# A change to a kernel

A Trainium2 kernel in raw Bass. Each change is traced through the code before it is run; then its result is given, and at the end why.

## The inputs

From the reference program:

~~~python
D_MODEL = 1024
BATCH = 1
SEQ = 256
DEPTH = 2
CHUNK = 64
GDN_HEADS = 4
GDN_DK = 128
GDN_DV = 128
CONV_K = 4
GDN_QK = GDN_HEADS * GDN_DK
GDN_V = GDN_HEADS * GDN_DV
CONV_CH = 2 * GDN_QK + GDN_V
SWA_Q_HEADS = 8
SWA_KV_HEADS = 2
SWA_HEAD_DIM = 64
SWA_Q = SWA_Q_HEADS * SWA_HEAD_DIM
SWA_KV = SWA_KV_HEADS * SWA_HEAD_DIM
WINDOW = 128
WINDOW_CHUNKS = WINDOW // CHUNK
ROT_DIM = SWA_HEAD_DIM // 4
ROPE_THETA = 500000.0
D_FF = 3584
N_EXPERTS = 8
TOP_K = 2
EPS = 1e-6
IN_SPLITS = (GDN_QK, GDN_QK, GDN_V, GDN_V, GDN_HEADS, GDN_HEADS,
             SWA_Q, SWA_KV, SWA_KV, D_MODEL, D_MODEL)
IN_WIDTH = sum(IN_SPLITS)
kernel_name = "hybrid_gdn_swa_moe_block"
~~~

The reference program's inputs, by name, type and shape:

~~~text
x: float32 [1, 256, 1024]
c: float32 [1, 1024]
positions: int32 [1, 256]
ada_w: float32 [2, 1024, 6144]
ada_b: float32 [2, 6144]
norm_mix_w: float32 [2, 1024]
norm_ffn_w: float32 [2, 1024]
w_in: float32 [2, 1024, 4872]
conv_w: float32 [2, 4, 1536]
a_log: float32 [2, 4]
dt_bias: float32 [2, 4]
gdn_norm_w: float32 [2, 128]
sinks: float32 [2, 8]
w_a_out: float32 [2, 512, 1024]
w_b_out: float32 [2, 512, 1024]
w_mix_out: float32 [2, 1024, 1024]
ffn_w_gate: float32 [1, 1024, 3584]
ffn_w_up: float32 [1, 1024, 3584]
ffn_w_down: float32 [1, 3584, 1024]
router_w: float32 [1, 1024, 8]
router_b: float32 [1, 8]
moe_w_gate: float32 [1, 8, 1024, 3584]
moe_w_up: float32 [1, 8, 1024, 3584]
moe_w_down: float32 [1, 8, 3584, 1024]
final_norm_w: float32 [1024]
~~~

## The kernel

This version passes the check below. Parts that the changes do not touch are left out, as marked.

~~~python
import math
from contextlib import ExitStack
import numpy as np
import concourse.bass as bass
from concourse import mybir
F32 = mybir.dt.float32
F32R = mybir.dt.float32r
BF16 = mybir.dt.bfloat16
I32 = mybir.dt.int32
ALU = mybir.AluOpType
ACT = mybir.ActivationFunctionType
AX = mybir.AxisListType
P = 128
# ... lines 14 to 17 left out
def build_program(nc, x, c, positions, ada_w, ada_b, norm_mix_w, norm_ffn_w, w_in, conv_w, a_log,
# ... lines 19 to 22 left out
    L = ada_w.shape[0]
    KO = D // P
# ... lines 25 to 32 left out
    F = ffn_w_gate.shape[2]
    E = moe_w_gate.shape[1]
    FC = F // 512
# ... lines 36 to 43 left out
    RAWW = T + PAD
# ... lines 45 to 61 stand in the diff
            units.append((("wb", l, cc), True))
        for cc in range(2):
# ... lines 64 to 78 stand in the diff
    split_keys = [k for k, pe_ in units if pe_]
# ... lines 80 to 86 stand in the diff
        moe_units += [("g", fc, 0), ("g", fc, 1), ("u", fc, 0), ("u", fc, 1)]
        if fc > 0:
            moe_units += [("d", fc - 1, 0), ("d", fc - 1, 1)]
    moe_units += [("d", FC - 1, 0), ("d", FC - 1, 1)]
    mp = {k: n for n, k in enumerate(moe_units)}
# ... lines 92 to 95 left out
    def unit_dram(key):
        kind, l = key[0], key[1]
        if kind == "ada":
            q, kh = key[2:]
# ... lines 100 to 110 left out
        if kind == "mix":
            cc, kh = key[2:]
# ... lines 113 to 119 left out
    with ctx:
        def sb(name, shape, dt=F32, where=ctx):
            return where.enter_context(nc.sbuf_tensor(name, shape, dt))
        def sem(name):
# ... lines 124 to 131 stand in the diff
        ident = sb("ident", [P, P])
        ones = sb("ones", [P, P])
# ... lines 134 to 137 left out
        am0 = sb("am0", [P, P], BF16)
# ... lines 139 to 144 stand in the diff
        one_c = sb("one_c", [P, 1])
# ... lines 146 to 167 left out
        def wk(at, *shape):
            n = int(np.prod(shape))
            v = work[:, at:at + n]
            if len(shape) == 2:
                return v.rearrange("p (a b) -> p a b", a=shape[0])
            if len(shape) == 3:
                return v.rearrange("p (a b c) -> p a b c", a=shape[0], b=shape[1])
# ... lines 175 to 181 stand in the diff
        rw_raw = wk(14784, KO * E)
# ... lines 183 to 217 left out
        y_tmp = wk(11008, 4, T)
# ... lines 219 to 224 stand in the diff
        f_hi = [sb(f"f_hi{i}", [P, 2, T], F32R, gf) for i in range(2)]
# ... lines 226 to 238 stand in the diff
        e_xf = sb("e_xf", [P, KO, P], F32, ge)
        xg_hi = sb("xg_hi", [P, KO, P], F32R, ge)
        xg_lo = sb("xg_lo", [P, KO, P], F32R, ge)
        e_g = [sb(f"e_g{i}", [P, 512], F32, ge) for i in range(2)]
        e_h = [sb(f"e_h{i}", [P, 512], F32, ge) for i in range(2)]
        h_hi = [sb(f"h_hi{i}", [P, 4, P], F32R, ge) for i in range(2)]
        h_lo = [sb(f"h_lo{i}", [P, 4, P], F32R, ge) for i in range(2)]
        e_y = sb("e_y", [P, D], F32, ge)
        e_p = sb("e_p", [P, TB, P], F32, ge)
# ... lines 248 to 254 stand in the diff
        lg = sb("lg", [P, 12, TB, E], F32, ge)
        rsm = sb("rsm", [P, 24, E], F32, ge)
        slot_of = sb("slot_of", [P, TB, E + 4], F32, ge)
        wt_of = sb("wt_of", [P, TB, E + 4], F32, ge)
        cur = sb("cur", [P, 4, TB], F32, ge)
        metaf = sb("metaf", [P, 4], F32, ge)
        ge.close()
        landed = [sem(f"landed{i}") for i in range(RING)]
        taken = sem("taken")
# ... lines 264 to 276 left out
        small_hi = sem("small_hi")
# ... lines 278 to 283 stand in the diff
        rstd_s = sem("rstd_ready")
# ... lines 285 to 340 left out
        gate_s = sem("gates_ready")
# ... lines 342 to 344 left out
        xf_s = sem("channel_mixer_added")
# ... lines 346 to 355 left out
        fs_s = sem("ffn_silu")
        fh_s = sem("ffn_hidden")
# ... lines 358 to 369 left out
        xg_s = sem("xg_ready")
# ... lines 371 to 385 left out
        landed_at, level = [], [0] * RING
        for u, (key, _) in enumerate(units):
# ... lines 388 to 390 left out
        COL_AB, COL_C, COL_GN = P, P + L * 48, P + L * 48 + KO
# ... lines 392 to 402 left out
        def _(sp):
# ... lines 404 to 417 left out
            def load(u):
                key = units[u][0]
# ... lines 420 to 453 left out
            def expert_loads(item, e):
                for n, (kind, fc, half) in enumerate(moe_units):
                    sp.wait_ge(taken, U0 + n - RING + 1 + item * MU)
# ... lines 457 to 469 left out
            n_items = sp.value_load(meta[0:1, 0:1], min_val=E, max_val=E + 3)
# ... lines 471 to 479 left out
        def _(pool):
            n_chain = [0]
            def link(ins):
                n_chain[0] += 1
                ins.then_inc(pool_c, 1)
                pool.wait_ge(pool_c, n_chain[0])
            def keep(view, pattern, base, mult, op=ALU.is_ge, fill=0.0):
                link(pool.affine_select(out=view, in_=view, compare_op=op, fill=fill, base=base,
                                        pattern=pattern, channel_multiplier=mult))
# ... lines 489 to 494 stand in the diff
                               pattern=[[-1, P]], channel_multiplier=1).then_inc(consts, 1)
# ... lines 496 to 499 left out
            pool.tensor_copy(one_c[:], ones[:, 0:1]).then_inc(consts, 1)
# ... lines 501 to 506 left out
            for lev in range(7):
# ... lines 508 to 513 left out
                first = w if lev < 6 else 0
# ... lines 515 to 525 left out
            for l in range(L):
# ... lines 527 to 535 left out
                pool.tensor_tensor(x2, pr[2], pr[3], ALU.add).then_inc(rot_s, 1)
# ... lines 537 to 544 left out
        def _(act):
            n_chain = [0]
            def link(ins):
                n_chain[0] += 1
                ins.then_inc(act_c, 1)
                act.wait_ge(act_c, n_chain[0])
            done = [0]
            def hi(n, u_wait, ring_slot, buf, free):
                act.wait_ge(landed[ring_slot], u_wait)
                if free is not None:
                    act.wait_ge(split_used, free)
                act.copy(w_hi[buf][:], ring[:, ring_slot, :]).then_inc(hi_ready, 1)
            def ahead(key, by=1):
                upto = min(s_of[key] + by, S0 - 1)
# ... lines 559 to 569 stand in the diff
                                   ACT.Square, accum_out=stat[:, tb:tb + 1]).then_inc(ssq, 1)
# ... lines 571 to 573 left out
            def h_high(m, tmp):
                for kp in range(4):
                    act.wait_ge(hmod, 4 * m + kp + 1)
                    act.copy(hT_hi[:, 2 * kp:2 * kp + 2, :], tmp[:, 2 * kp:2 * kp + 2, :]).then_inc(h_hi_s, 1)
            act.wait_ge(cols_s, 1)
            act.activation(c_silu[:], cols[:, COL_C:COL_C + KO], ACT.Silu).then_inc(csil, 1)
            act.wait_ge(rope_pre, 1)
            act.activation(rope[:].rearrange("p t k e -> p (t k e)"), ang[:, 5, :], ACT.Sin).then_inc(rope_s, 1)
            act.copy(ba_hi[:].rearrange("p l k n -> p (l k n)"), ba_raw).then_inc(small_hi, 1)
            act.copy(rw_hi[:].rearrange("p k n -> p (k n)"), rw_raw).then_inc(small_hi, 1)
            for l in range(L):
                if l == 0:
# ... lines 586 to 593 stand in the diff
                    act.activation(qkv[:, 2 * j:2 * j + 2, :], cv[j % 2], ACT.Silu).then_inc(qkv_s, 1)
# ... lines 595 to 600 left out
                for j in range(6):
# ... lines 602 to 604 left out
                    act.copy(raw[j % 2][:, :, PAD:], ps[j % 2][:].rearrange("p (a b) -> p a b", a=2)).then_inc(raw_s, 1)
# ... lines 606 to 608 left out
                for j in (6, 7):
                    product(("qkvz", l, j))
                    act.activation(qkv[:, 2 * j:2 * j + 2, :].rearrange("p a b -> p (a b)"), ps[j % 2][:],
                                   ACT.Silu).then_inc(qkv_s, 1)
                product(("swq", l, 1))
# ... lines 614 to 620 stand in the diff
                    act.copy(a_v[:, tb, :], ps[tb][:, P:2 * P]).then_inc(sw_s, 1)
# ... lines 622 to 640 left out
                act.copy(a_kT, ps[2][:, 0:T]).then_inc(att_a, 1)
# ... lines 642 to 671 left out
                                   ACT.Exp).then_inc(exps_s, 1)
# ... lines 673 to 679 stand in the diff
                    act.copy(dst.rearrange("p h d -> p (h d)"), ps[2 + n][:]).then_inc(tok_s, 1)
                for j in range(5):
                    gate(j)
                for n in range(NCH):
                    rows = slice((n % 2) * CHUNK, (n % 2 + 1) * CHUNK)
                    if n < 3:
                        ahead(("gate", l, 5 + n), 0)
                    act.wait_ge(vn_ps, NCH * l + n + 1)
                    act.copy(v_new[rows].rearrange("p h d -> p (h d)"), ps[5][rows, :]).then_inc(vn_s, 1)
                    act.wait_ge(o_ps, NCH * l + n + 1)
                    act.copy(OT[:, :, n * CHUNK:(n + 1) * CHUNK],
# ... lines 691 to 696 stand in the diff
# ... lines 697 to 703 left out
                act.copy(oa_hi[:], OT).then_inc(oa_h, 1)
                for cc in range(2):
                    ahead(("wb", l, cc), 1)
                    act.wait_ge(yb_s, 4 * l + 3 + cc)
                    act.copy(hT_hi[:, 4 * cc:4 * cc + 4, :], y_sum[:, 4 * cc:4 * cc + 4, :]).then_inc(y_hi_s, 1)
                ahead(("mix", l, 1, 1), 1)
                act.wait_ge(mix_s, 4 * (l + 1))
                if l == 0:
                    ahead(("fg", 0), 1)
# ... lines 713 to 733 stand in the diff
# ... lines 734 to 737 left out
            act.copy(xg_hi[:], e_xf[:]).then_inc(xgh_s, 1)
            act.copy(stat[:, 9:10], one_c[:]).then_inc(ms_s, 1)
            act.wait_ge(route_s, 1)
            n_items = act.value_load(meta[0:1, 0:1], min_val=E, max_val=E + 3)
            def copy_y(i):
                act.wait_ge(cb_ps, 4 * i + 1)
                act.wait_ge(split_used, S0 + MU * i)
                for n in range(2):
                    act.copy(e_y[:, n * 512:(n + 1) * 512], ps[6 + n][:]).then_inc(y_c, 1)
            with act.Fori(0, n_items) as i:
                def split(p):
                    act.wait_ge(landed[p % RING],
                                16 * (MU // RING) * i + (level[p % RING] + 16 * (p // RING + 1)))
                    act.wait_ge(split_used, MU * i + (S0 + p - NS_MOE + 1))
                    act.copy(w_hi[p % NS_MOE][:], ring[:, p % RING, :]).then_inc(hi_ready, 1)
# ... lines 753 to 755 left out
                for p, (kind, fc, half) in enumerate(moe_units):
                    if p + 2 < MU:
                        split(p + 2)
                    if kind == "g" and half == 1:
                        act.wait_ge(split_used, MU * i + (S0 + p + 1))
                        act.wait_ge(mh_s, FC * i + max(fc, 1))
                        act.activation(e_g[fc % 2][:], ps[2 * (fc % 2)][:], ACT.Silu).then_inc(ms_s, 1)
                    f = turned_after.get(p)
                    if f is not None:
                        act.wait_ge(mt_ps, FC * i + (f + 2))
                        act.wait_ge(split_used, MU * i + (S0 + (mp[("d", f - 2, 1)] + 1 if f >= 2 else 0)))
                        act.copy(h_hi[f % 2][:].rearrange("p a b -> p (a b)"), ps[4][:]).then_inc(mhh_s, 1)
                    if (kind, fc, half) == ("d", FC - 2, 1):
                        act.wait_ge(ga_s, 2 * i + 4)
                        act.wait_ge(split_used, MU * i + (S0 + mp[("u", FC - 1, 1)] + 1))
                        act.copy(xg_hi[:], e_xf[:]).then_inc(xgh_s, 1)
            copy_y(n_items)
            act.wait_ge(xf_s, 2)
            norm(4, e_tmp)
        @block.tensor
        def _(pe):
# ... lines 777 to 780 left out
            def by_channel(o, wh, wl, xh, xl, start, stop):
                pe.matmul(o, wh, xh, start=start, stop=False)
                pe.matmul(o, wh, xl, start=False, stop=False)
# ... lines 784 to 792 stand in the diff
                pe.wait_ge(xn_s, 2 * m + 2)
                for kp in range(4):
                    for k in range(2):
                        for tb in range(TB):
                            ins = pe.transpose(ps[4 + kp][:, k * T + tb * P:k * T + (tb + 1) * P],
                                               xn[:, tb, (2 * kp + k) * P:(2 * kp + k + 1) * P], ident[:])
                    ins.then_inc(xnT, 1)
            def two_blocks(key, bank):
                wh, wl = parts(key, KO)
                for t in range(2):
                    for ko in range(KO):
                        ins = by_channel(ps[bank][:, t * T:(t + 1) * T], wh[:, ko, t * P:(t + 1) * P],
                                         wl[:, ko, t * P:(t + 1) * P], hT_hi[:, ko, :], hT_lo[:, ko, :],
                                         ko == 0, ko == KO - 1)
                ins.then_inc(split_used, 1)
            def gate_row(n, dg, banks):
                pe.wait_ge(gtd_s, n)
                for k in range(2):
                    ins = pe.matmul(ps[banks[k]][:], ones[:],
                                    dg[:, 4 * k:4 * k + 4, :].rearrange("p a b -> p (a b)"), start=True, stop=True)
                ins.then_inc(gt_ps, 1)
            pe.wait_ge(consts, 1)
            pe.wait_ge(setup_in, SETUP_IN)
# ... lines 816 to 833 stand in the diff
# ... lines 834 to 838 left out
# ... lines 839 to 845 stand in the diff
                    two_blocks(("qkvz", l, j), j % 2)
# ... lines 847 to 849 left out
                for kh in range(2):
# ... lines 851 to 950 left out
                for n in range(4):
                    src = (vT, kT)[n // 2]
                    for h in range(H):
# ... lines 954 to 959 stand in the diff
                        if lev > 1:
                            pe.wait_ge(xx_s, 10 * l + 2 * (lev - 2) + tb + 1)
                        for h in range(H):
                            n = tb * H + h
# ... lines 964 to 972 stand in the diff
                            n = tb * H + h
                            if lev < 5:
# ... lines 975 to 980 left out
                for n in range(NCH):
# ... lines 982 to 1007 left out
                    if n < NCH - 1:
                        for h in range(H):
# ... lines 1010 to 1017 stand in the diff
                                    start=True, stop=True)
                ins.then_inc(on_ps, 1)
                pe.wait_ge(gate_s, 8 * (l + 1))
                for br, (xh, xl, ready) in enumerate(((oa_hi, oa_lo, oa_s), (ob_hi, ob_lo, att_d))):
                    pe.wait_ge(ready, (l + 1) * (NATT_D if br else 1))
                    for cc in range(2):
# ... lines 1024 to 1026 left out
                        for t in range(4):
                            bank = ps[4 * br + 2 * cc + t // 2]
# ... lines 1029 to 1035 left out
                for cc in range(2):
                    for kh in range(2):
                        wh, wl = parts(("mix", l, cc, kh), 4)
                        pe.wait_ge(y_s, 2 * l + kh + 1)
# ... lines 1040 to 1045 left out
                if l == 0:
                    turn_x(1, f_xn)
                    pe.wait_ge(h_s, 8)
                    def f_down(i):
                        wh, wl = parts(("fd", i), 2)
                        pe.wait_ge(fhl_s, i + 1)
                        for tb in range(TB):
                            for hf in range(2):
                                for ft in range(2):
                                    cs = slice(hf * 512, (hf + 1) * 512)
                                    ins = by_token(ps[4 + 2 * tb + hf][:], f_hi[i % 2][:, ft, tokens(tb)],
                                                   f_lo[i % 2][:, ft, tokens(tb)], wh[:, ft, cs], wl[:, ft, cs],
# ... lines 1058 to 1073 stand in the diff
                for ko in range(KO):
# ... lines 1075 to 1078 left out
            pe.matmul(ps[3][:, 0:P], ones[:], upper[:], start=True, stop=True).then_inc(logit_ps, 1)
# ... lines 1080 to 1082 left out
            pe.matmul(ps[5][:, E:2 * E], ones[:], sel[0], start=True, stop=False).then_inc(cb_ps, 1)
            pe.matmul(ps[5][:, E:2 * E], upper[:], sel[1], start=False, stop=True)
            pe.matmul(ps[5][:, 2 * E:3 * E], ones[:], sel[0], start=True, stop=False)
            pe.matmul(ps[5][:, 2 * E:3 * E], ones[:], sel[1], start=False, stop=True).then_inc(pos_ps, 1)
            pe.wait_ge(route_s, 1)
            n_items = pe.value_load(meta[0:1, 0:1], min_val=E, max_val=E + 3)
# ... lines 1089 to 1108 left out
            with pe.Fori(0, n_items) as i:
                for p, (kind, fc, half) in enumerate(moe_units):
                    b = p % NS_MOE
                    pe.wait_ge(taken, MU * i + (U0 + p + 1))
                    if kind in "gu":
                        if p == 0:
                            pe.wait_ge(xg_s, i + 1)
                        if half == 0:
                            pe.wait_ge(ms_s if kind == "g" else mh_s, FC * i + max(fc, 1))
                        wh, wl = (w[b][:].rearrange("p (k n) -> p k n", k=4) for w in (w_hi, w_lo))
                        bank = ps[2 * (fc % 2) + (kind == "u")]
# ... lines 1120 to 1123 left out
                    else:
                        if half == 0:
                            pe.wait_ge(mhl_s, FC * i + (fc + 2))
# ... lines 1127 to 1140 left out
                    if f is not None:
                        pe.wait_ge(mh_s, FC * i + (f + 2))
                        pe.wait_ge(mhl_s, FC * i + (f + 1))
# ... lines 1144 to 1156 left out
                    if p == mp[("g", 4, 1)]:
# ... lines 1158 to 1164 stand in the diff
            def mark(ins):
# ... lines 1166 to 1168 left out
            def link(ins):
                dve.wait_ge(dve_c, mark(ins))
            def f32(t):
                return t.bitcast(F32)
# ... lines 1173 to 1175 left out
            def take(u):
                key = units[u][0]
# ... lines 1178 to 1190 stand in the diff
                    if kh == 0 and kk == 0:
                        ins = dve.tensor_scalar(acc, w[:, kk, :], ck, None, ALU.mult)
                    else:
                        ins = dve.scalar_tensor_tensor(acc, w[:, kk, :], ck, acc, ALU.mult, ALU.add)
                    if kk < 3:
                        link(ins)
                    else:
                        ins.then_inc(taken, 1)
            def take_upto(u):
                while done[0] <= u:
                    take(done[0])
                    done[0] += 1
            def ahead(key, by=1):
                take_upto(u_of[split_keys[min(s_of[key] + by, S0 - 1)]])
            def product(key, by=1):
                ahead(key, by)
                dve.wait_ge(split_used, s_of[key] + 1)
# ... lines 1208 to 1232 left out
            def gate_diag(n, l, v, dg):
                dve.tensor_tensor(dg, wide(ident[:], [P, KO, P], 1),
                                  wide(adac[:, l, v * KO:(v + 1) * KO], [P, KO, P], 2), ALU.mult).then_inc(gtd_s, 1)
            def gate_copy(n, gt, banks):
                dve.wait_ge(gt_ps, n)
                for k in range(2):
                    ins = dve.tensor_copy(gt[:, k * 512:(k + 1) * 512], ps[banks[k]][:])
                link(ins)
            dve.wait_ge(prm_t, 1)
            dve.tensor_copy(cols[:], ps[0][:, 0:2 * P]).then_inc(cols_s, 1)
# ... lines 1243 to 1266 left out
                              f32(ba_hi[:]).rearrange("p l k n -> p (l k n)"), ALU.subtract).then_inc(small_lo, 1)
# ... lines 1268 to 1279 stand in the diff
                dve.wait_ge(h_s, 8 * l + 4)
# ... lines 1281 to 1288 left out
                for j in range(6):
# ... lines 1290 to 1294 left out
                    for tap in range(CTAPS):
                        for t in range(2):
# ... lines 1297 to 1300 left out
                            else:
                                dve.wait_ge(dve_c, at[t])
                                ins = dve.scalar_tensor_tensor(cv[j % 2][:, t, :], src, cols[:, cc:cc + 1],
                                                               cv[j % 2][:, t, :], ALU.mult, ALU.add)
                            if tap == CTAPS - 1 and t == 1:
# ... lines 1306 to 1312 stand in the diff
                dve.wait_ge(beta_e, l + 1)
                link(dve.tensor_scalar(gb[:, 0], gb[:, 0], 1.0, None, ALU.add))
                dve.reciprocal(gb[:, 1], gb[:, 0])
                link(dve.scalar_tensor_tensor(gb[:, 2], gb[:, 2], 0.0, gb[:, 4], ALU.max, ALU.add))
# ... lines 1317 to 1327 left out
                for tb in range(TB):
                    keys, per = P * (tb + 1), 4 // (tb + 1)
                    am = (am0, am1)[tb]
                    for n in range(NQH // per):
                        t = T_SCORE[tb] + n
                        dve.wait_ge(att_ps, NTASK * l + t + 1)
                        dve.scalar_tensor_tensor(a_s[:, n * per:(n + 1) * per, 0:keys],
                                                 ps[t % 4][:].rearrange("p (h k) -> p h k", h=per), float(DH) ** -0.5,
                                                 wide(am[:], [P, per, keys], 1), ALU.mult, ALU.add).then_inc(att_d, 1)
                    dve.wait_ge(att_d, NATT_D * l + (2, 8)[tb])
                    link(dve.tensor_reduce(smax[:, 0, :], a_s[:, :, 0:keys], AX.X, ALU.max))
# ... lines 1339 to 1344 stand in the diff
                    dve.tensor_tensor(a_s[:, :, 0:keys], a_s[:, :, 0:keys],
# ... lines 1346 to 1368 left out
                dve.tensor_tensor(kT, kT, ED, ALU.mult)
# ... lines 1370 to 1375 stand in the diff
                                            ps[6 + tb][:].rearrange("p (h c) -> p h c", h=H),
                                            wide(lev_mask[:, 0, :], [P, H, P], 1), ALU.mult)
                link(ins)
                eye = wide(ident[:], [P, TB * H, P], 1)
# ... lines 1380 to 1382 left out
                for lev in range(1, 6):
                    ahead(("gate", l, lev - 1), 1)
                    for tb in range(TB):
                        heads = slice(tb * H, (tb + 1) * H)
                        dve.wait_ge(u_ps, 10 * l + 2 * (lev - 1) + tb + 1)
                        if lev > 1:
                            dve.wait_ge(xu_ps, 10 * l + 2 * (lev - 2) + tb + 1)
                        dve.tensor_tensor(U[:, heads, :], ps[4 + tb][:].rearrange("p (h c) -> p h c", h=H),
                                          wide(lev_mask[:, lev, :], [P, H, P], 1), ALU.mult).then_inc(u_s, 1)
                    for tb in range(TB):
                        heads = slice(tb * H, (tb + 1) * H)
                        dve.wait_ge(xu_ps, 10 * l + 2 * (lev - 1) + tb + 1)
# ... lines 1395 to 1400 left out
                for n in range(NCH):
# ... lines 1402 to 1408 left out
                    if n < NCH - 1:
# ... lines 1410 to 1413 left out
                        else:
                            dve.wait_ge(st_s, 3 * l + n)
                            for h in range(H):
# ... lines 1417 to 1422 stand in the diff
                link(dve.scalar_tensor_tensor(OT, OT, gn, o_r, ALU.mult, ALU.mult))
# ... lines 1424 to 1426 left out
                dve.wait_ge(gate_s, 8 * (l + 1))
                for br in range(2):
                    for cc in range(2):
                        product((("wa", "wb")[br], l, cc), 1)
                        for n in range(2):
                            got = ps[4 * br + 2 * cc + n][:].rearrange("p (a b) -> p a b", a=2)
                            gate = gate_sb[:, 8 * br + 4 * cc + 2 * n:8 * br + 4 * cc + 2 * n + 2, :]
# ... lines 1434 to 1450 left out
                for cc in range(2):
# ... lines 1452 to 1456 left out
                    for tb in range(TB):
                        dve.tensor_tensor(xs[:, tb, cs], xs[:, tb, cs], m_xt[:, tb, :], ALU.add).then_inc(mix_s, 1)
                dve.wait_ge(mix_s, 4 * (l + 1))
                if l == 0:
# ... lines 1461 to 1478 stand in the diff
                            ins = dve.tensor_tensor(f_xn[:, tb, cs], ps[4 + 2 * tb + hf][:], f_gt[:, cs], ALU.mult)
                            if hf == 1:
                                link(ins)
                        ins = dve.tensor_tensor(xs[:, tb, :], xs[:, tb, :], f_xn[:, tb, :], ALU.add)
                        if tb == TB - 1:
                            ins.then_inc(xf_s, 1)
                    dve.wait_ge(xf_s, 1)
# ... lines 1486 to 1504 left out
            dve.tensor_tensor(lg[:, 6], lg[:, 2], lg[:, 4], ALU.add).then_inc(sel_s, 1)
# ... lines 1506 to 1573 left out
            n_items = dve.value_load(meta[0:1, 0:1], min_val=E, max_val=E + 3)
            with dve.Fori(0, n_items) as i:
                def low(p):
                    dve.wait_ge(hi_ready, MU * i + (S0 + p + 1))
                    dve.tensor_tensor(w_lo[p % NS_MOE][:], ring[:, p % RING, :], f32(w_hi[p % NS_MOE][:]),
                                      ALU.subtract).then_inc(taken, 1)
                low(0)
                low(1)
                for p, (kind, fc, half) in enumerate(moe_units):
# ... lines 1583 to 1591 left out
                    if kind == "u" and half == 1:
                        dve.wait_ge(ms_s, FC * i + (fc + 2))
                        dve.wait_ge(split_used, MU * i + (S0 + p + 1))
                        dve.wait_ge(mt_ps, FC * i + max(fc, 1))
# ... lines 1596 to 1598 left out
                    if f is not None:
                        dve.wait_ge(mhh_s, FC * i + (f + 1))
# ... lines 1601 to 1610 left out
                    if (kind, fc, half) == ("d", FC - 2, 1):
# ... lines 1612 to 1618 stand in the diff
            dve.tensor_tensor(xs[:], xs[:], e_acc[:], ALU.add).then_inc(xf_s, 1)
            dve.wait_ge(xf_s, 2)
# ... lines 1621 to 1630 left out
def kernel(**inputs):
# ... lines 1632 to 1635 left out
    for name in INPUTS:
        a = np.ascontiguousarray(inputs[name])
        arrays[f"in_{name}_dram"] = a
        args.append(nc.dram_tensor(f"in_{name}_dram", a.shape, mybir.dt.from_np(a.dtype),
                                   kind="ExternalInput").ap())
    shape = tuple(inputs["x"].shape)
    args.append(nc.dram_tensor("out_dram", shape, F32, kind="ExternalOutput").ap())
# ... lines 1643 to 1645 left out
~~~

## The check

Each version is built for the chip and then run in the instruction-level simulator with its race detector on. The run must end, and the outputs must be finite and agree with the reference within bounds. A version can fail by a data race, a semaphore race, a deadlock, NaN or inf, wrong values, a read of memory that it has not written, or a refusal by the build. The simulator fills memory that was never written with NaN and refuses most reads of bytes that still belong to an earlier tile.

## Change 1, to the kernel above

~~~diff
--- before.py
+++ after.py
@@ -45,17 +45,26 @@
     RING = 6
     UW = 2048
     units = []
-    for q in range(12):
+    NQ, NQA = 12, 4
+    for q in range(NQA):
         for kh in range(2):
             units.append((("ada", 0, q, kh), False))
+    ada0 = [("ada", 0, q, kh) for q in range(NQA, NQ) for kh in range(2)]
+    def ada_units(n):
+        for _ in range(n):
+            units.append((ada0.pop(0), False))
     def mixer_units(l):
         for j in range(8):
             units.append((("qkvz", l, j), True))
         for kh in range(2):
             units.append((("swq", l, kh), True))
         units.append((("swkv", l), True))
+        if l == 0:
+            ada_units(5)
         for j in range(8):
             units.append((("gate", l, j), True))
+            if l == 0:
+                ada_units(1 if j < 5 else 2)
         for cc in range(2):
             units.append((("wa", l, cc), True))
         for cc in range(2):
@@ -64,15 +73,16 @@
             for kh in range(2):
                 units.append((("mix", l, cc, kh), True))
     mixer_units(0)
-    ada1 = [("ada", 1, q, kh) for q in range(12) for kh in range(2)]
+    ada1 = [("ada", 1, q, kh) for q in range(NQ) for kh in range(2)]
     for i in range(2 * FC):
         units.append((("fg", i), True))
+        if ada1:
+            units.append((ada1.pop(0), False))
         units.append((("fu", i), True))
+        if ada1:
+            units.append((ada1.pop(0), False))
         if i > 0:
             units.append((("fd", i - 1), True))
-        for _ in range(2):
-            if ada1:
-                units.append((ada1.pop(0), False))
     units.append((("fd", 2 * FC - 1), True))
     mixer_units(1)
     u_of = {k: n for n, (k, _) in enumerate(units)}
@@ -80,7 +90,16 @@
     s_of = {k: n for n, k in enumerate(split_keys)}
     U0, S0 = len(units), len(split_keys)
     MU = 6 * FC
-    NS_PRE, NS_MOE = 2, 3
+    NS_MIX, NS_FFN, NS_MOE = 2, 3, 3
+    buf_of, free_at, last_in, n_ffn = [], [], {}, 0
+    for s, k in enumerate(split_keys):
+        if k[0] in ("fg", "fu", "fd"):
+            b, n_ffn = n_ffn % NS_FFN, n_ffn + 1
+        else:
+            b = s % NS_MIX
+        buf_of.append(b)
+        free_at.append(last_in[b] + 1 if b in last_in else None)
+        last_in[b] = s
     assert not ada1 and U0 % RING == 0 and MU % RING == 0 and S0 % NS_MOE == 0 and MU % NS_MOE == 0
     moe_units = []
     for fc in range(FC):
@@ -124,8 +143,8 @@
             return ctx.enter_context(nc.semaphore(name))
         ps = [ctx.enter_context(nc.psum_tensor(f"bank{b}", [P, 512], F32)) for b in range(8)]
         ring = sb("ring", [P, RING, UW])
-        w_hi = [sb(f"w_hi{i}", [P, UW], F32R) for i in range(NS_PRE)]
-        w_lo = [sb(f"w_lo{i}", [P, UW], F32R) for i in range(NS_PRE)]
+        w_hi = [sb(f"w_hi{i}", [P, UW], F32R) for i in range(NS_MIX)]
+        w_lo = [sb(f"w_lo{i}", [P, UW], F32R) for i in range(NS_MIX)]
         xs = sb("xs", [P, TB, D])
         hT_hi = sb("hT_hi", [P, KO, T], F32R)
         hT_lo = sb("hT_lo", [P, KO, T], F32R)
@@ -139,6 +158,9 @@
         am1 = sb("am1", [P, 2 * P], BF16)
         cols = sb("cols", [P, 2 * P])
         c_silu = sb("c_silu", [P, KO])
+        ada_acc = sb("ada_acc", [P, 2, 512])
+        ada_rows = sb("ada_rows", [P, 512])
+        pick = sb("pick", [P, 2 * NQ - 1])
         adac = sb("adac", [P, L, 48])
         wsc = sb("wsc", [P, KO])
         eps_c = sb("eps_c", [P, 1])
@@ -175,7 +197,6 @@
             return v
         m_xn = wk(0, TB, D)
         m_tmp = wk(4096, KO, T)
-        m_acc = wk(8192, 12, 512)
         prm_a = wk(14400, P)
         prm_b = wk(14528, P)
         ba_raw = wk(14656, L * KO * 8)
@@ -219,6 +240,8 @@
         m_gt = wk(2048, D)
         m_dg = wk(3072, KO, P)
         m_xt = wk(13056, 2, 512)
+        w_hi.append(sb("w_hi2", [P, UW], F32R))
+        w_lo.append(sb("w_lo2", [P, UW], F32R))
         gf = ExitStack()
         f_xn = sb("f_xn", [P, TB, D], F32, gf)
         f_tmp = sb("f_tmp", [P, KO, T], F32, gf)
@@ -226,13 +249,10 @@
         f_lo = [sb(f"f_lo{i}", [P, 2, T], F32R, gf) for i in range(2)]
         f_g = [sb(f"f_g{i}", [P, 2, T], F32, gf) for i in range(2)]
         f_h = sb("f_h", [P, 2, T], F32, gf)
-        f_acc = sb("f_acc", [P, 12, 512], F32, gf)
         f_gt = sb("f_gt", [P, D], F32, gf)
         f_dg = sb("f_dg", [P, KO, P], F32, gf)
         gf.close()
         ge = ExitStack()
-        w_hi.append(sb("w_hi2", [P, UW], F32R, ge))
-        w_lo.append(sb("w_lo2", [P, UW], F32R, ge))
         e_xn = sb("e_xn", [P, TB, D], F32, ge)
         e_tmp = sb("e_tmp", [P, KO, T], F32, ge)
         e_acc = sb("e_acc", [P, TB, D], F32, ge)
@@ -248,7 +268,6 @@
         e_pw = sb("e_pw", [P, TB, P], F32, ge)
         e_pwT = sb("e_pwT", [P, T], F32, ge)
         e_gt = sb("e_gt", [P, D], F32, ge)
-        e_dg = sb("e_dg", [P, KO, P], F32, ge)
         fw_row = sb("fw_row", [P, D], F32, ge)
         upper = sb("upper", [P, P], F32, ge)
         slots = sb("slots", [P, P], F32, ge)
@@ -278,6 +297,9 @@
         small_lo = sem("small_lo")
         rope_pre = sem("rope_angles")
         rope_s = sem("rope_ready")
+        ada_used = sem("ada_acc_used")
+        ada_sum = sem("ada_rows_in_psum")
+        ada_row = sem("ada_rows_ready")
         ada_ps = sem("ada_cols_in_psum")
         ada_s = sem("ada_cols_ready")
         ssq = sem("square_sums")
@@ -489,6 +511,8 @@
             pool.memset(prm_b, 0.0).then_inc(zeroed, 1)
             pool.memset(eps_c[:], EPS)
             pool.memset(one_c[:], 1.0)
+            link(pool.memset(pick[:], 0.0))
+            pool.memset(pick[:, NQ - 1:NQ], 1.0)
             link(pool.memset(ones[:], 1.0))
             link(pool.memset(ident[:], 0.0))
             pool.affine_select(out=ident[:], in_=ident[:], compare_op=ALU.not_equal, fill=1.0, base=0,
@@ -559,11 +583,14 @@
                 while done[0] <= upto:
                     s = done[0]
                     u = u_of[split_keys[s]]
-                    hi(s, landed_at[u], u % RING, s % NS_PRE, s - NS_PRE + 1 if s >= NS_PRE else None)
+                    hi(s, landed_at[u], u % RING, buf_of[s], free_at[s])
                     done[0] += 1
             def product(key, by=1):
                 ahead(key, by)
                 act.wait_ge(split_used, s_of[key] + 1)
+            def ada_copy(n, bank):
+                act.wait_ge(ada_sum, n)
+                act.copy(ada_rows[0:NQ, :], ps[bank][0:NQ, :]).then_inc(ada_row, 1)
             def norm(m, tmp):
                 for tb in range(TB):
                     act.activation(tmp[:, tb * 4:(tb + 1) * 4, :].rearrange("p a b -> p (a b)"), xs[:, tb, :],
@@ -586,8 +613,9 @@
                     act.wait_ge(x_in, 16)
                 else:
                     act.wait_ge(xf_s, 1)
-                    act.wait_ge(ada_ps, l + 1)
                 norm(2 * l, m_tmp)
+                if l == 0:
+                    ada_copy(1, 0)
                 h_high(2 * l, m_tmp)
                 def silu_of(j):
                     act.wait_ge(conv_s, 6 * l + j + 1)
@@ -614,7 +642,7 @@
                 for tb in range(TB):
                     act.copy(a_qk[:, tb, 0:NQH, :].rearrange("p (j g) d -> p g j d", g=G),
                              ps[2 + tb][:].rearrange("p (g j d) -> p g j d", g=G, j=J)).then_inc(sw_s, 1)
-                product(("swkv", l))
+                product(("swkv", l), 0)
                 for tb in range(TB):
                     act.copy(a_qk[:, tb, NQH:NQH + G, :],
                              ps[tb][:, 0:P].rearrange("p (g d) -> p g d", g=G)).then_inc(sw_s, 1)
@@ -673,7 +701,8 @@
                 def gate(j):
                     product(("gate", l, j))
                     act.activation(gate_sb[:, 2 * j:2 * j + 2, :].rearrange("p a b -> p (a b)"),
-                                   ps[j % 2][:], ACT.Sigmoid).then_inc(gate_s, 1)
+                                   ps[0][:], ACT.Sigmoid).then_inc(gate_s, 1)
+                ahead(("gate", l, 0), 1)
                 for n in range(4):
                     act.wait_ge(tok_ps, 4 * l + n + 1)
                     dst = (v_tok, k_tok)[n // 2][:, n % 2]
@@ -691,6 +720,8 @@
                              ps[7][:, 0:H * CHUNK].rearrange("p (h c) -> p h c", h=H)).then_inc(o_s, 1)
                     if n < 3:
                         gate(5 + n)
+                if l == 0:
+                    ada_copy(2, 1)
                 ahead(("wa", l, 1), 0)
                 act.wait_ge(o_s, NCH * (l + 1))
                 act.activation(o_sq, OT, ACT.Square).then_inc(osq_s, 1)
@@ -713,21 +744,22 @@
                     norm(1, f_tmp)
                     h_high(1, f_tmp)
                     def f_silu(i):
-                        product(("fg", i))
+                        product(("fg", i), 2)
                         if i >= 2:
                             act.wait_ge(fh_s, i - 1)
-                        act.activation(f_g[i % 2][:].rearrange("p a b -> p (a b)"), ps[2 * (i % 2)][:],
+                        act.activation(f_g[i % 2][:].rearrange("p a b -> p (a b)"), ps[0][:],
                                        ACT.Silu).then_inc(fs_s, 1)
                     def f_high(i):
                         if i >= 2:
-                            ahead(("fd", i - 2), 1)
                             act.wait_ge(split_used, s_of[("fd", i - 2)] + 1)
                         act.wait_ge(fh_s, i + 1)
                         act.copy(f_hi[i % 2][:], f_h[:]).then_inc(fhh_s, 1)
                     for i in range(2 * FC):
                         f_silu(i)
-                        ahead(("fu", i), 1)
+                        ahead(("fu", i), 2)
                         f_high(i)
+                        if i == NQ:
+                            ada_copy(3, 3)
                     ahead(("qkvz", 1, 0), 0)
             act.wait_ge(mix_s, 4 * L)
             norm(3, e_tmp)
@@ -784,9 +816,19 @@
                 return pe.matmul(o, wl, xh, start=False, stop=stop)
             def parts(key, k):
                 pe.wait_ge(taken, u_of[key] + 1)
-                b = s_of[key] % NS_PRE
+                b = buf_of[s_of[key]]
                 return (w_hi[b][:].rearrange("p (k n) -> p k n", k=k),
                         w_lo[b][:].rearrange("p (k n) -> p k n", k=k))
+            def ada_piece(l, q, bank, first, last):
+                pe.wait_ge(taken, u_of[("ada", l, q, 1)] + 1)
+                pe.matmul(ps[bank][0:NQ, :], pick[:, NQ - 1 - q:2 * NQ - 1 - q], ada_acc[:, (NQ * l + q) % 2, :],
+                          start=first, stop=last).then_inc(ada_sum if last else ada_used, 1)
+            def ada_turn(n, bank):
+                pe.wait_ge(ada_row, n)
+                for t in range(4):
+                    ins = pe.transpose(ps[bank][:, NQ * t:NQ * (t + 1)], ada_rows[0:NQ, t * P:(t + 1) * P],
+                                       ident[0:NQ, 0:NQ])
+                ins.then_inc(ada_ps, 1)
             def tokens(tb):
                 return slice(tb * P, (tb + 1) * P)
             def turn_x(m, xn):
@@ -816,18 +858,11 @@
             pe.transpose(ps[0][:, 0:P], prm_a, ident[:])
             pe.transpose(ps[0][:, P:2 * P], prm_b, ident[:]).then_inc(prm_t, 1)
             for l in range(L):
-                if l == 1:
-                    pe.wait_ge(fh_s, 2 * FC)
-                    pe.wait_ge(xf_s, 1)
-                else:
+                if l == 0:
                     pe.wait_ge(cols_s, 1)
-                acc = m_acc if l == 0 else f_acc
-                for q in range(12):
-                    pe.wait_ge(taken, u_of[("ada", l, q, 1)] + 1)
-                    for t in range(4):
-                        ins = pe.matmul(ps[0][:, 4 * q + t:4 * q + t + 1], acc[:, q, t * P:(t + 1) * P],
-                                        ones[:, 0:1], start=True, stop=True)
-                ins.then_inc(ada_ps, 1)
+                    for q in range(NQA):
+                        ada_piece(0, q, 0, q == 0, q == NQA - 1)
+                    ada_turn(1, 0)
                 turn_x(2 * l, m_xn)
                 pe.wait_ge(h_s, 4 * (2 * l) + 4)
                 pe.wait_ge(small_lo, 2)
@@ -839,7 +874,8 @@
                 def l2(j):
                     pe.wait_ge(sq_s, 4 * l + j + 1)
                     pe.matmul(ps[4 + j][:], ones[:], sq[j % 2], start=True, stop=True).then_inc(l2_ps, 1)
-                pe.wait_ge(ada_s, l + 1)
+                if l == 0:
+                    pe.wait_ge(ada_s, 1)
                 for j in range(8):
                     if j >= 2:
                         pe.wait_ge(raw_s, 6 * l + min(j - 1, 6))
@@ -954,6 +990,9 @@
                         ins = pe.transpose(ps[2 + n][:, h * P:(h + 1) * P], src[:, h, tokens(n % 2)], ident[:])
                     ins.then_inc(tok_ps, 1)
                 pe.wait_ge(tok_s, 4 * (l + 1))
+                if l == 0:
+                    for q in (4, 5):
+                        ada_piece(0, q, 1, q == 4, False)
                 pe.wait_ge(inv0, l + 1)
                 for lev in range(1, 6):
                     for tb in range(TB):
@@ -964,9 +1003,11 @@
                             ins = pe.matmul(ps[4 + tb][:, h * P:(h + 1) * P], LT[:, n, :], X[:, n, :],
                                             start=True, stop=True)
                         ins.then_inc(u_ps, 1)
-                    if lev > 2:
-                        pe.wait_ge(gate_s, 8 * l + lev - 2)
-                    two_blocks(("gate", l, lev - 1), (lev - 1) % 2)
+                    if lev > 1:
+                        pe.wait_ge(gate_s, 8 * l + lev - 1)
+                    two_blocks(("gate", l, lev - 1), 0)
+                    if l == 0 and lev in (2, 4):
+                        ada_piece(0, 5 + lev // 2, 1, False, False)
                     for tb in range(TB):
                         pe.wait_ge(u_s, 10 * l + 2 * (lev - 1) + tb + 1)
                         for h in range(H):
@@ -1010,8 +1051,13 @@
                             ins = pe.matmul(ps[6][:, h * P:(h + 1) * P], k_tok[rows, tb, h, :], v_new[rows, h, :],
                                             start=True, stop=True)
                         ins.then_inc(su_ps, 1)
-                        pe.wait_ge(gate_s, 8 * l + 4 + n)
-                        two_blocks(("gate", l, 5 + n), (5 + n) % 2)
+                        pe.wait_ge(gate_s, 8 * l + 5 + n)
+                        two_blocks(("gate", l, 5 + n), 0)
+                        if l == 0:
+                            ada_piece(0, 8 + n, 1, False, False)
+                if l == 0:
+                    ada_piece(0, 11, 1, False, True)
+                    ada_turn(2, 1)
                 pe.wait_ge(osq_s, l + 1)
                 for n in range(2):
                     ins = pe.matmul(ps[4 + n][:], ones[:], o_sq[:, 2 * n:2 * n + 2, :].rearrange("p a b -> p (a b)"),
@@ -1058,16 +1104,20 @@
                                                    i == 0 and ft == 0, i == 2 * FC - 1 and ft == 1)
                         ins.then_inc(split_used, 1)
                     for i in range(2 * FC):
-                        if i >= 2:
-                            pe.wait_ge(fs_s, i - 1)
-                        two_blocks(("fg", i), 2 * (i % 2))
-                        if i >= 2:
-                            pe.wait_ge(fh_s, i - 1)
-                        two_blocks(("fu", i), 2 * (i % 2) + 1)
+                        if i:
+                            pe.wait_ge(fs_s, i)
+                        two_blocks(("fg", i), 0)
+                        if i:
+                            pe.wait_ge(fh_s, i)
+                        two_blocks(("fu", i), 1)
                         if i:
                             f_down(i - 1)
+                        if i < NQ:
+                            ada_piece(1, i, 3, i == 0, i == NQ - 1)
+                        if i == NQ:
+                            ada_turn(3, 3)
                     f_down(2 * FC - 1)
-                    gate_row(2, f_dg, (0, 1))
+                    gate_row(2, f_dg, (2, 3))
             turn_x(3, e_xn)
             pe.wait_ge(h_s, 16)
             for tb in range(TB):
@@ -1158,7 +1208,7 @@
                         gather(1, 2 * i + 3)
             for k in range(4):
                 combine(n_items, k)
-            gate_row(4, e_dg, (0, 1))
+            gate_row(4, e_xf, (0, 1))
         @block.vector
         def _(dve):
             n_chain = [0]
@@ -1178,13 +1228,21 @@
                 if key[0] != "ada":
                     s = s_of[key]
                     dve.wait_ge(hi_ready, s + 1)
-                    dve.tensor_tensor(w_lo[s % NS_PRE][:], ring[:, u % RING, :], f32(w_hi[s % NS_PRE][:]),
+                    dve.tensor_tensor(w_lo[buf_of[s]][:], ring[:, u % RING, :], f32(w_hi[buf_of[s]][:]),
                                       ALU.subtract).then_inc(taken, 1)
                     return
                 l, q, kh = key[1:]
-                acc = (m_acc if l == 0 else f_acc)[:, q, :]
+                n = NQ * l + q
+                acc = ada_acc[:, n % 2, :]
                 dve.wait_ge(landed[u % RING], landed_at[u])
-                dve.wait_ge(taken, u)
+                if kh == 0 and n >= 2:
+                    dve.wait_ge(ada_used, n - 1 - (n - 2 >= NQA - 1) - (n - 2 >= NQ - 1))
+                    if n - 2 == NQA - 1:
+                        dve.wait_ge(ada_sum, 1)
+                    if n - 2 == NQ - 1:
+                        dve.wait_ge(ada_sum, 2)
+                if kh == 1:
+                    dve.wait_ge(taken, u_of[("ada", l, q, 0)] + 1)
                 w = ring[:, u % RING, :].rearrange("p (k n) -> p k n", k=4)
                 for kk in range(4):
                     ck = c_silu[:, 4 * kh + kk:4 * kh + kk + 1]
@@ -1268,12 +1326,17 @@
             dve.tensor_tensor(rw_lo[:].rearrange("p k n -> p (k n)"), rw_raw,
                               f32(rw_hi[:]).rearrange("p k n -> p (k n)"), ALU.subtract).then_inc(small_lo, 1)
             dve.wait_ge(csil, 1)
-            take_upto(u_of[("ada", 0, 11, 1)])
+            def ada_columns(n, l, bank, q0, q1):
+                dve.wait_ge(ada_ps, n)
+                dve.tensor_tensor(adac[:, l, 4 * q0:4 * q1].rearrange("p (q t) -> p q t", t=4),
+                                  ps[bank][:, 0:48].rearrange("p (t q) -> p q t", t=4)[:, q0:q1],
+                                  cols[:, COL_AB + 48 * l + 4 * q0:COL_AB + 48 * l + 4 * q1]
+                                  .rearrange("p (q t) -> p q t", t=4), ALU.add).then_inc(ada_s, 1)
+            take_upto(u_of[("ada", 0, NQA - 1, 1)])
             for l in range(L):
-                dve.wait_ge(ada_ps, l + 1)
-                dve.tensor_tensor(adac[:, l, :], ps[0][:, 0:48], cols[:, COL_AB + 48 * l:COL_AB + 48 * (l + 1)],
-                                  ALU.add).then_inc(ada_s, 1)
-                dve.wait_ge(ada_s, l + 1)
+                if l == 0:
+                    ada_columns(1, 0, 0, 0, NQA)
+                    dve.wait_ge(ada_s, 1)
                 norm(2 * l, m_xn)
                 modulate(2 * l, m_tmp)
                 ahead(("qkvz", l, 0), 1)
@@ -1306,7 +1369,7 @@
                                 ins.then_inc(conv_s, 1)
                             else:
                                 at[t] = mark(ins)
-                ahead(("swkv", l), 1)
+                ahead(("swkv", l), 0)
                 dve.wait_ge(rinv_s, l + 1)
                 dve.scalar_tensor_tensor(qT, qT, float(DK) ** -0.5, rinv[:, 0:4, :], ALU.mult, ALU.mult)
                 dve.tensor_tensor(kT, kT, rinv[:, 4:8, :], ALU.mult).then_inc(qkn_s, 1)
@@ -1339,6 +1402,8 @@
                     link(dve.tensor_tensor(smax[:, 1, :], smax[:, 0, :], sink_rows[:, l, :], ALU.max))
                     dve.tensor_tensor(smax[:, 3, :], sink_rows[:, l, :], smax[:, 1, :], ALU.subtract)
                     dve.tensor_scalar(smax[:, 0, :], smax[:, 1, :], -1.0, None, ALU.mult).then_inc(mx_s, 1)
+                    if l == 0:
+                        take_upto(u_of[("ada", 0, 4 + tb, 1)])
                     dve.wait_ge(pe_s, TB * l + tb + 1)
                     link(dve.tensor_tensor(smax[:, 1, :], smax[:, 2, :], smax[:, 3, :], ALU.add))
                     link(dve.reciprocal(smax[:, 2, :], smax[:, 1, :]))
@@ -1370,6 +1435,7 @@
                 dve.tensor_tensor(KB, KB, EG, ALU.mult)
                 dve.tensor_copy(egl[:], EG.rearrange("p h (n c) -> p h n c", c=CHUNK)[:, :, :, CHUNK - 1])
                 dve.tensor_tensor(qT, qT, EG, ALU.mult).then_inc(kgb_s, 1)
+                ahead(("gate", l, 0), 0)
                 dve.wait_ge(l0_ps, l + 1)
                 for tb in range(TB):
                     ins = dve.tensor_tensor(U[:, tb * H:(tb + 1) * H, :],
@@ -1417,6 +1483,10 @@
                                 ins = dve.scalar_tensor_tensor(state[:, h, :], state[:, h, :], egl[:, h, n:n + 1],
                                                                ps[6][:, h * P:(h + 1) * P], ALU.mult, ALU.add)
                             ins.then_inc(st_s, 1)
+                if l == 0:
+                    take_upto(u_of[("ada", 0, NQ - 1, 1)])
+                    ada_columns(2, 0, 1, NQA, NQ)
+                    dve.wait_ge(ada_s, 2)
                 ahead(("wa", l, 1), 0)
                 dve.wait_ge(on_s, l + 1)
                 gn = cols[:, COL_GN + l:COL_GN + l + 1]
@@ -1461,18 +1531,21 @@
                     norm(1, f_xn)
                     modulate(1, f_tmp)
                     for i in range(2 * FC):
-                        ahead(("fg", i), 1)
+                        ahead(("fg", i), 2)
                         dve.wait_ge(fs_s, i + 1)
-                        product(("fu", i), 1)
+                        product(("fu", i), 2)
                         if i:
                             dve.wait_ge(fhh_s, i)
                         dve.tensor_tensor(f_h[:].rearrange("p a b -> p (a b)"), f_g[i % 2][:].rearrange("p a b -> p (a b)"),
-                                          ps[2 * (i % 2) + 1][:], ALU.mult).then_inc(fh_s, 1)
+                                          ps[1][:], ALU.mult).then_inc(fh_s, 1)
                         dve.wait_ge(fhh_s, i + 1)
                         dve.tensor_tensor(f_lo[i % 2][:], f_h[:], f32(f_hi[i % 2][:]), ALU.subtract).then_inc(fhl_s, 1)
-                    gate_diag(2, 0, 5, f_dg[:])
+                        if i == NQ:
+                            ada_columns(3, 1, 3, 0, NQ)
+                            dve.wait_ge(ada_s, 3)
+                            gate_diag(2, 0, 5, f_dg[:])
                     product(("fd", 2 * FC - 1), 1)
-                    gate_copy(2, f_gt, (0, 1))
+                    gate_copy(2, f_gt, (2, 3))
                     for tb in range(TB):
                         for hf in range(2):
                             cs = slice(hf * 512, (hf + 1) * 512)
@@ -1612,7 +1685,8 @@
                         gathered_low(i + 2)
             for k in range(4):
                 combined(n_items, k)
-            gate_diag(4, 1, 5, e_dg[:])
+            dve.wait_ge(xg_s, n_items + 1)
+            gate_diag(4, 1, 5, e_xf[:])
             gate_copy(4, e_gt, (0, 1))
             dve.wait_ge(cb_s, 4 * n_items + 5)
             link(dve.tensor_tensor(e_acc[:], e_acc[:], wide(e_gt[:], [P, TB, D], 1), ALU.mult))
~~~

### Trace

1. Hunks in order.
- Units: layer-0 ada pieces q0–3 come first, q4–11 after swkv and among the gates. Layer-1 pieces sit one after each `fg` and `fu`.
- `buf_of`/`free_at`: two split buffers for the mixer, three for the FFN.
- Buffers: `ada_acc` [P,2,512], `ada_rows`, `pick` added; `m_acc`, `f_acc`, `e_dg` removed; `w_hi2`/`w_lo2` leave `ge` for `ctx`, ahead of `gf`.
- Semaphores `ada_used`, `ada_sum`, `ada_row`; Pool fills `pick`.
- ACT: `ada_copy`, split look-ahead, gates from bank 0, `f_silu` from bank 0.
- PE: `ada_piece`, `ada_turn` in banks 0, 1, 3; waits dropped at l=1; gates to bank 0, fg/fu to banks 0/1, gate row 2 to banks 2/3, gate row 4 from `e_xf`.
- DVE: new waits in `take`, `ada_columns`, moved takes, `gate_diag` moved.

2. Arithmetic of the pieces. `pick` is zero but for column 11. `pick[:, 11-q:23-q]` has width 12 with its one at local column q, so the product puts the partition sum of piece q in row q and adds zero elsewhere. `ada_turn` puts block t in columns 12t..12t+11, and the `"p (t q) -> p q t"` view writes `adac` column 4q+t, as before. Bank 0 takes q0–3, bank 1 q4–11, bank 3 all twelve of layer 1. Each start flag is on the first piece and each stop on the last. Operands are fp32, output is 12 by 512 in one bank, and the transposes use a 12 by 12 identity. Legal.

3. Is `pick` written before use? Its zero memset is linked, then the one is stored; the later linked memsets and the `affine_select` with `consts` follow on Pool, and PE waits `consts` 1. This is the pattern by which `eps_c` is published. Closed.

4. Does the reuse count of `ada_acc` hold? Piece n overwrites slot n%2, needing piece m=n-2 finished. Non-last pieces raise `ada_used`, and the last ones (3, 11, 23) raise `ada_sum`. For n=2 the wait is 1. For n=5, m=3: `ada_used` 3 and `ada_sum` 1. For n=6: 4. For n=12, m=10: 11-1=10. For n=13, m=11: 12-2=10 and `ada_sum` 2. For n=23, m=21: 22-2=20. All equal the true counts. Between halves, kh=1 waits `taken` at the kh=0 unit plus one, and the inner steps are linked. `taken` rises only from DVE in unit order. Exact.

5. Unit order in layer 0: u0–7 are q0–3, qkvz 8–15, swq 16–17, swkv 18, then q4a,q4b,q5a,q5b,q6a 19–23, gate0 24, q6b 25, gate1 26, q7a 27, gate2 28, q7b 29, gate3 30, q8a 31, gate4 32, q8b 33, gate5 34, q9 35–36, gate6 37, q10 38–39, gate7 40, q11 41–42, wa 43. Five plus five plus six is sixteen, so `ada0` is emptied and U0 is unchanged. Twenty-four layer-1 units empty over i=0..11.

6. Can the first phase lock? DVE takes u0–7, waiting only on PE pieces 0, 1; ACT reaches `ada_copy(1, 0)` after its square sums; PE turns; DVE adds and waits `ada_s` 1 before normalising. ACT's `h_high` comes after the copy. PE waits `ada_s` 1 before qkvz writes bank 0. Only columns of q0–3 (shift and scale, 16 columns) are needed there. Closed; where layer 0's gate diagonal is built is in left-out lines.

7. Can DVE stall at q6a before PE reaches piece 4? `ahead(("gate", l, 0), 0)` takes u23, needing `ada_used` 4. Piece 4 follows `pe.wait_ge(tok_s, ...)` but precedes `pe.wait_ge(inv0, l + 1)`. The token copies need ACT's gate0/gate1 splits: gate1 is u26, whose ring slot is freed by u20, taken in the softmax at tb=0. `kgb_s` is issued before the stall. No cycle.

8. Inversion levels. DVE lev 2 takes u27 (piece 5), lev 4 takes u31, needing piece 6, which PE issues at lev 2 with u25 taken at lev 1. Piece 7 at lev 4 needs u29, taken at lev 3. In the chunk loop DVE's own takes are left out; with a look-ahead of zero or one the q10 take needs piece 8, issued at PE n=0 with u33 already taken, and q11a needs piece 9, issued at n=1. Piece 11 is met by `take_upto`. Closed on the printed lines.

9. Banks 0 and 1. Gate j waits for j earlier `gate_s`: lev 2 waits 1, lev 5 waits 4, gate5 waits 5, gate7 waits 7. Bank 1 accumulates over a long stretch, but all printed gate writes have left it; the other visible uses are banks 4–7 and the token banks 2–5. After `ada_turn(2, 1)` DVE reads bank 1 ahead of its output norm, and PE waits `oa_s` before the wa products reach banks 0–3. `ada_rows` is rewritten only after `ada_sum` 2, behind turn 1 on PE, and the skill's TensorE page states that matmuls complete in program order. Closed.

10. FFN buffers. s runs fg0=27 (buf 0, free at 27), fu0=28 (buf 1, free at 26), fg1=29 (buf 2, no wait), fu1=30 (free at 28), fd0=31 (free at 29). Back in the mixer s=69 has buf 1, free at 68; s=70 buf 0, free at 67. Does the unguarded buffer 2 collide with `work`, which it may alias? ACT first splits fg1 in `f_silu(0)`, after `mix_s` 4, where `norm(1, f_tmp)` already overwrote mixer scratch. At l=1 DVE reaches `m_xn` only after `xf_s`, behind the last `fd`. Ordered as far as printed.

11. FFN progress. At trip i ACT splits through fd(i-1), needing fd(i-2), which PE did in trip i-1 from `fhl_s` i-1. Then it splits fg(i+1), needing fg(i), already waited. DVE's A(i) waits for piece i-2 of PE trip i-2. Bank 0 is guarded by `fs_s` i, bank 1 by `fh_s` i. At i=12 PE does fd11 then the turn, ACT copies after `f_high(12)`, DVE waits `ada_ps` 3 after `f_lo`; fd11 was taken under fg12's look-ahead. PE's `split_used` order fg, fu, fd(i-1) matches the units. No cycle.

12. Dropped l=1 waits. Bank 0's last reader is `f_silu(13)`, seen by DVE through `fs_s` 14; bank 1's is DVE. PE's `xn_s` wait of `turn_x(2)` follows both. ACT's dropped `ada_ps` guarded the removed `f_acc`; `xf_s` 1 covers `f_xn`. Gate row 2 overwrites bank 3 only after `gtd_s` 2, issued after `ada_s` 3.

13. Tail. DVE waits `xg_s` n_items+1 before using `e_xf`; one gather precedes the loop and one runs per item, so that count is reached and ACT's copy precedes the last. In the expert phase `ada_acc`, `ada_rows`, `pick` and removed `e_dg` net 535 floats; the total cannot be formed.

14. No step leads to a failure. The riskiest new access is the write of `ada_acc` after piece n-2, closed by `dve.wait_ge(ada_used, n - 1 - (n - 2 >= NQA - 1) - (n - 2 >= NQ - 1))` with the two `ada_sum` waits. What is left is aliasing and takes in unprinted lines. The forecast is a pass.

Verdict before the run: it passes the check (chance of passing: 81 in 100).

### Result

The version passed the check.

## Why change 1 passed

A near version deadlocked:

~~~text
DeadlockException: Deadlock detected!
simulate(): machine quiescent with 39 timeline(s) still parked — deadlock:
  core 0 I-1116: parked on SemWait { wait: SyncWait { sync_type: semaphore, id: 179, ant_name: Some("swa_copied"), wait_mode: sem_ge_imm, wait_value: Some(12), wait_reg: None }, receive_overhead_ns: 35 }
  core 0 I-1378: parked on SemWait { wait: SyncWait { sync_type: semaphore, id: 125, ant_name: Some("ada_rows_in_psum"), wait_mode: sem_ge_imm, wait_value: Some(2), wait_reg: None }, receive_overhead_ns: 8 }
[cut]
~~~

From that version to this one:

~~~diff
--- before.py
+++ after.py
@@ -1485,4 +1485,5 @@
                             ins.then_inc(st_s, 1)
                 if l == 0:
+                    take_upto(u_of[("ada", 0, NQ - 1, 1)])
                     ada_columns(2, 0, 1, NQA, NQ)
                     dve.wait_ge(ada_s, 2)
~~~

The riskiest place is the end of layer 0's chunk loop on the vector queue. The units put both halves of the last layer-0 ada piece, u41 and u42, between gate 7 (u40) and the first `wa` (u43).

`ada_columns(2, 0, 1, NQA, NQ)` begins with `dve.wait_ge(ada_ps, n)`, n being 2. That count comes from `ada_turn(2, 1)`, which waits `ada_row` 2. The scalar engine gives that after `act.wait_ge(ada_sum, n)`. `ada_sum` 2 comes from `ada_piece(0, 11, 1, False, True)`, which waits `taken` 43, and only the vector queue raises `taken`.

The line `take_upto(u_of[("ada", 0, NQ - 1, 1)])` supplies it first. The next printed take, `ahead(("wa", l, 1), 0)`, stands after the wait and is too late.

The near version lacks only that line. Its message has one instruction parked on "ada_rows_in_psum" at 2: the scalar engine's `ada_copy(2, 1)`. The other printed wait, "swa_copied" at 12, is likely a downstream layer-1 wait, since the scalar engine raises `sw_s` six times a layer. The vector wait itself is likely in the cut part.

The rule, an engine must not wait for what only its own later instruction releases, comes from the code and the message.

The trace in hindsight. Step 8 decided it, in one clause: "Piece 11 is met by `take_upto`". It did not write out the cycle that the line breaks, and step 14 named the reuse of `ada_acc` as the riskiest access instead.

The recount agrees: sixteen halves of layer-0 pieces (eight pieces) after swkv, `ada_used` waits of 1, 3, 4, 10, 10 and 20, FFN splits 27 to 68, and a net 535 floats.

Steps 6, 8 and 10 rested partly on left-out lines. The near run indicates that the vector engine's unprinted chunk-loop takes do not reach u42. The pass shows no fault in the simulator from the aliasing and unprinted takes left open in step 14; the chip was not run.

To carry over. When weight pieces are spread through a kernel and their sum is awaited on the same queue that prepares them, check that the last piece is taken before that wait, not by a look-ahead that stands after it.
